# A change to a kernel

A Trainium2 kernel in raw Bass. Each change is traced through the code before it is run; then its result is given, and at the end why.

## The inputs

From the reference program:

~~~python
D_MODEL = 1024
BATCH = 1
SEQ = 256
DEPTH = 1
GRID_W = 64
CTX_LEN = 256
HEAD_DIM = 64
ATTN_HEADS = 8
ATTN_KV_HEADS = 2
GQA_GROUP = ATTN_HEADS // ATTN_KV_HEADS
RET_HEADS = 8
ATTN_WIDTH = ATTN_HEADS * HEAD_DIM
KV_WIDTH = ATTN_KV_HEADS * HEAD_DIM
RET_WIDTH = RET_HEADS * HEAD_DIM
MIX_WIDTH = ATTN_WIDTH + RET_WIDTH
IN_PROJ_WIDTH = ATTN_WIDTH + 2 * KV_WIDTH + 4 * RET_WIDTH
SPLITS = (ATTN_WIDTH, ATTN_WIDTH + KV_WIDTH, ATTN_WIDTH + 2 * KV_WIDTH,
          ATTN_WIDTH + 2 * KV_WIDTH + RET_WIDTH, ATTN_WIDTH + 2 * KV_WIDTH + 2 * RET_WIDTH,
          ATTN_WIDTH + 2 * KV_WIDTH + 3 * RET_WIDTH)
FFN_HIDDEN = -(-8 * D_MODEL // (3 * 256)) * 256
N_MOD = 6
QBLOCK = 128
RET_CHUNK = 128
ROPE_BASE = 10000.0
ATTN_SCALE = HEAD_DIM ** -0.5
EPS = 1e-6
D_MIX = D_MODEL
HGRN_W = D_MIX // 2
CONV_W = D_MIX - HGRN_W
HGRN_HEADS = 4
HGRN_DV = HGRN_W // HGRN_HEADS
HGRN_DK = 128
HGRN_F = HGRN_HEADS * HGRN_DK
CONV_GROUPS = 8
CONV_K = 3
CHUNK = 64
def setup_inputs(seed=0):
    out = dict(first_inputs(seed))
    for name, value in second_inputs(seed + 1).items():
        if name != "x":
            out[name + "_2"] = value
    return out
def setup_inputs(seed=0):
    import zlib
    import numpy as np
    out = dict(_drawn_inputs(seed))
    spreads = {}
    factors = {'g_post_mix': 2.733,
     'g_post_ffn': 2.841,
     'q_norm_g': 8.0,
     'k_norm_g': 8.0,
     'ffn1_norm_2': 5.902,
     'mix_norm_2': 2.919,
     'lb_param_2': 8.0,
     'hgrn_out_norm_2': 8.0,
     'xattn_norm_2': 8.0,
     'mem_norm_2': 8.0,
     'ffn2_norm_2': 24.046,
     'final_norm_2': 8.085}
    for name, (base, spread) in spreads.items():
        noise = np.random.default_rng([zlib.crc32(name.encode()), seed]).standard_normal(out[name].shape)
        drawn = base * np.exp(spread * noise) if base else spread * noise
        out[name] = __import__('jax').numpy.asarray(drawn.astype(out[name].dtype))
    for name, factor in factors.items():
        out[name] = (out[name] * factor).astype(out[name].dtype)
    return out
~~~

## The kernel

This version passes the check below. Parts that the changes do not touch are left out, as marked.

~~~python
from contextlib import ExitStack
import math
import numpy as np
import concourse.bass as bass
from concourse import mybir
F32 = mybir.dt.float32
F32R = mybir.dt.float32r
I32 = mybir.dt.int32
ALU = mybir.AluOpType
ACT = mybir.ActivationFunctionType
AX = mybir.AxisListType
P = 128
T = 256
TB = T // P
D = 1024
KC = D // P
HD = 64
HEADS = 8
# ... lines 19 to 25 left out
MEM_HD = D // MEM_HEADS
EPS = 1e-6
# ... lines 28 to 36 stand in the diff
W_V[1] = W_DN[0] + UP
# ... lines 38 to 44 left out
W_DN[2] = W_UP[2] + 2 * UP
# ... lines 46 to 64 stand in the diff
    mods = []
# ... lines 66 to 79 stand in the diff
_at = 0
# ... lines 81 to 85 left out
N_COLS = _at
# ... lines 87 to 95 left out
    ident = np.eye(P, dtype=np.float32)
    fixed = np.concatenate([ident, np.ones((P, P), np.float32)], axis=1)
# ... lines 98 to 102 left out
    rows = lambda a: np.broadcast_to(a, (P, a.shape[-1]))
    ctx_dist = np.stack([T - 1 - i, T - 1 - (i + P), i, i + P], axis=1)
    inv = (10000.0 ** (-np.arange(HD // 4, dtype=np.float32) / (HD // 4))).astype(np.float32)
    row, col = np.floor(t / 64), t % 64
# ... lines 107 to 112 left out
    src, dst = np.arange(P)[:, None], np.arange(P)[None, :]
# ... lines 114 to 128 left out
    def streamed(self, name, bank):
        self.of[name] = (bank, self.fills[bank], None)
        self.fills[bank] += 1
    def signalled(self, name, bank):
        self.of[name] = (bank, self.fills[bank], self.signals[bank])
        self.fills[bank] += 1
        self.signals[bank] += 1
FIRST_T = [(stage, q) for stage in ("xT", "ctxT") for q in range(4)]
def plan_banks():
    plan = BankPlan()
# ... lines 139 to 147 left out
        for tb in range(TB):
            for half in range(2):
                plan.streamed(("down", f, tb, half), tb * 2 + half)
    def four_transposes(stage, banks=(4, 5, 6, 7)):
        for q, b in enumerate(banks):
            plan.signalled((stage, q), b)
# ... lines 154 to 159 stand in the diff
    plan.signalled(("modT", 0), 7)
    for tile in range(4):
        plan.streamed(("kr", tile), tile)
# ... lines 163 to 170 stand in the diff
    plan.streamed(("mod_row", 2), 7)
    for tb in range(TB):
# ... lines 173 to 176 left out
    for tb in range(TB):
        plan.streamed(("qr", tb), 1 + tb)
    plan.signalled(("kaT", 0), 0)
    for tb in range(TB):
# ... lines 181 to 183 left out
    for q in range(2):
# ... lines 185 to 194 stand in the diff
    plan.streamed(("ret", 1), 2)
# ... lines 196 to 198 left out
        for tb in range(TB):
# ... lines 200 to 213 left out
        for tb, bank in enumerate(banks):
# ... lines 215 to 236 left out
        for tb in range(TB):
# ... lines 238 to 240 left out
        for tb in range(TB):
# ... lines 242 to 246 left out
    for half in range(2):
        for tb in range(TB):
# ... lines 249 to 251 left out
        for tb in range(TB):
# ... lines 253 to 256 left out
def two_blocks_kernel(nc, io):
    plan = plan_banks()
    sems = ExitStack()
    stack = ExitStack()
    named = {}
    def sem(name):
        if name not in named:
            named[name] = sems.enter_context(nc.semaphore(name))
        return named[name]
    with sems, stack:
# ... lines 267 to 276 stand in the diff
        hT_hi = sb("hT_hi", [P, KC, T], F32R)
        hT_lo = sb("hT_lo", [P, KC, T], F32R)
        xn = sb("xn", [P, TB, D])
        gain_row = lambda g, c: memV[:, c, g * 512:(g + 1) * 512]
        over = ExitStack()
# ... lines 282 to 290 stand in the diff
        fixed = sb("fixed", [P, 2 * P])
        cols = sb("cols", [P, N_COLS])
# ... lines 293 to 301 left out
        mod = sb("mod", [P, 48, 2])
# ... lines 303 to 306 left out
        ident = fixed[:, 0:P]
        ones = fixed[:, P:2 * P]
        def col(name, a=0, b=None):
            lo, hi = COLS[name]
            return cols[:, lo + a:(lo + b if b is not None else hi)]
# ... lines 312 to 325 left out
        def carve(start, *shape):
            n = int(np.prod(shape))
            assert start + n <= ARENA, (start, n)
            v = arena[:, start:start + n]
            if len(shape) == 2:
                return v.rearrange("p (a b) -> p a b", b=shape[1])
            if len(shape) == 3:
                return v.rearrange("p (a b c) -> p a b c", b=shape[1], c=shape[2])
            return v
        at = 4096
# ... lines 336 to 342 stand in the diff
        staged = carve(at, 4, 512)
# ... lines 344 to 357 stand in the diff
        ka_all = carve(at, 4, P); at += 512
# ... lines 359 to 368 left out
        row_inv = sb("row_inv", [P, 16])
# ... lines 370 to 374 left out
        at = 2048 + (LEVELS + 2) * P
# ... lines 376 to 396 left out
        bank = [stack.enter_context(nc.psum_tensor(f"bank{b}", [P, 512], F32)) for b in range(8)]
        bank_full = [sem(f"bank{b}_full") for b in range(8)]
# ... lines 399 to 406 stand in the diff
        def free(eng, name):
            b, k, _ = plan.of[name]
            if k:
                eng.wait_ge(bank_read[b], k)
            return bank[b]
        def filled(eng, name):
            b, _, s = plan.of[name]
            eng.wait_ge(bank_full[b], s + 1)
            return bank[b]
        def read_out(eng, name):
            b, k, _ = plan.of[name]
            eng.wait_ge(bank_read[b], k + 1)
        def bank_of(name):
            return bank[plan.of[name][0]]
# ... lines 421 to 434 left out
        def product_done(eng, name, c):
# ... lines 436 to 441 left out
            eng.wait_ge(split_used, unit + 1)
        def x_added(name, tb):
            return lambda eng: [read_out(eng, (*name, tb, c)) for c in range(2)]
        shift_buf = lambda k: shifted_T[:, k % 2, :].rearrange("p (a t) -> p a t", t=T)
# ... lines 446 to 469 stand in the diff
                sp.dma_start(raw[:, u % RING, :], io["weights"][u]).then_inc(raw_ready[u % RING], 16)
# ... lines 471 to 477 left out
            for tb in range(TB):
                sp.wait_ge(sem("out_ready"), tb + 1)
                sp.dma_start(io["out"][tb], xn[:, tb, :]).then_inc(sem("stored"), 16)
            sp.wait_ge(sem("stored"), 16 * TB)
        @block.scalar
        def _(act):
            def high_part(v_slot, u_slot, loads, used, waits=True):
# ... lines 485 to 492 stand in the diff
                while split[0] < min(n, N_W):
                    v = split[0]
                    u = RAW_AT[("w", v)]
                    high_part(v % RING, u % RING, 16 * (u // RING + 1), v - RING + 1, v >= RING)
                    split[0] += 1
            def used(v):
                act.wait_ge(split_used, v + 1)
# ... lines 500 to 505 left out
            def norm_stats(src, ready):
                ready(act)
                n = norms[0]
                norms[0] += 1
                if n:
                    act.wait_ge(sem("norm_rstd"), n)
                act.activation(squares_out[0], src[:, 0, :], ACT.Square, accum_out=ssq[:, 0:1]).then_inc(sem("norm_ss_a"), 1)
                act.wait_ge(sem("norm_ss_a"), n + 1)
# ... lines 514 to 520 stand in the diff
                for q in qs or range(n):
                    if shifted:
                        act.wait_ge(sem("full_T"), shifts[0] + 1)
                        act.activation(hi[:, 2 * q:2 * q + 2, :], shift_buf(shifts[0]), ACT.Copy).then_inc(sem("T_hi"), 1)
# ... lines 525 to 529 left out
                            .then_inc(sem("T_hi"), 1)
# ... lines 531 to 533 left out
                            .then_inc(sem("T_hi"), 1)
            shifts = [0]
            def copy_out(name, dst, func=ACT.Copy, n=512, scale=1.0):
                act.activation(dst, bank_of(name)[:, 0:n], func, scale=scale).then_inc(read_sem(name), 1)
# ... lines 538 to 543 left out
            act.wait_ge(sem("cols_loaded"), 16)
# ... lines 545 to 558 stand in the diff
            split_T(None, shifted=True, hi=hcT_hi, qs=[2, 3])
            act.wait_ge(sem("lg_neg"), 2)
            act.wait_ge(sem("const1_loaded"), 16)
            for fb in range(2):
                for jb in range(TB):
# ... lines 564 to 571 stand in the diff
                    b = filled(act, (name, q))
                    act.activation(dst[:, 2 * q:2 * q + 2, :].rearrange("p a t -> p (a t)"), b[:, :], ACT.Copy)\
                        .then_inc(read_sem((name, q)), 1)
            used(W_IN + 1)
# ... lines 576 to 582 stand in the diff
                copy_out(("vr", tile), vr[:, tile, :])
# ... lines 584 to 614 left out
# ... lines 615 to 621 stand in the diff
            for tb in range(TB):
# ... lines 623 to 631 stand in the diff
# ... lines 632 to 637 left out
            def query_decays(r):
# ... lines 639 to 641 left out
# ... lines 642 to 668 stand in the diff
# ... lines 669 to 673 left out
            for tb in range(TB):
                act.activation(hT_hi[:, 0:4, tb * P:(tb + 1) * P], bank_of(("att", tb))[:, :].rearrange("p (a t) -> p a t", t=P),
                               ACT.Copy).then_inc(sem("T_hi"), 1)
            for r in range(2, HEADS):
# ... lines 678 to 689 stand in the diff
            for tb in range(TB):
                act.wait_ge(sem("ret_centred"), tb + 1)
                act.activation(probs[:, tb, :], xn[:, tb, 512:1024], ACT.Square).then_inc(sem("ret_sq"), 1)
# ... lines 693 to 903 left out
        def _(dve):
            chained = [0]
            def chain(ins):
                chained[0] += 1
# ... lines 908 to 914 stand in the diff
                ins = dve.tensor_tensor(w_lo[:, v_slot, n], raw[:, u_slot, n], w_hi[:, v_slot, n].bitcast(F32), ALU.subtract)
                if last:
                    ins.then_inc(split_ready, 1)
            def low_to(n):
                while lows[0] < min(n, N_W):
                    v = lows[0]
                    low_part(v % RING, RAW_AT[("w", v)] % RING, v + 1)
                    lows[0] += 1
# ... lines 923 to 926 left out
            def norm_stats(src, ready):
                ready(dve)
                n = norms[0]
                norms[0] += 1
                dve.tensor_tensor_reduce(out=squares_out[0], in0=src[:, 1, :], in1=src[:, 1, :], scale=1.0, scalar=0.0,
                                         op0=ALU.mult, op1=ALU.add, accum_out=ssq[:, 1:2]).then_inc(sem("norm_ss_v"), 1)
                dve.wait_ge(sem("norm_rms"), n + 1)
                dve.reciprocal(rstd[:, :], rms[:, :]).then_inc(sem("norm_rstd"), 1)
                dve.wait_ge(sem("norm_rstd"), n + 1)
            def norm_scale(src, dst):
                dve.tensor_scalar(dst[:, 1, :], src[:, 1, :], rstd[:, 1:2], None, ALU.mult).then_inc(sem("xn_v"), 1)
# ... lines 938 to 956 left out
                    dve.wait_ge(sem("T_hi"), hi_seen[0])
# ... lines 958 to 973 left out
                    dve.wait_ge(sem("T_hi"), hi_seen[0])
# ... lines 975 to 1003 left out
            dve.wait_ge(sem("cols_loaded"), 16)
# ... lines 1005 to 1007 left out
            def mod_columns(g):
                b = filled(dve, ("modT", g))
                dve.tensor_tensor(mod[:, 16 * g:16 * g + 16, :].rearrange("p (j b) c -> p j b c", b=4),
                                  b[:, :].rearrange("p (b j r) -> p j b r", b=4, j=4)[:, :, :, 0:2],
# ... lines 1012 to 1019 stand in the diff
            sides = {"xT": ((a_mix[:, :, 0], mod[:, 0:8, 0]), hT_hi, hT_lo), "ctxT": ((a_mix[:, :, 1], mod[:, 0:8, 1]), hcT_hi, hcT_lo)}
            for n in range(4):
                shifted_T_parts([(name, *sides[name[0]]) for name in FIRST_T[2 * n:2 * n + 2]])
                if n < 3:
# ... lines 1024 to 1030 stand in the diff
                g = col("qk_gain", base, base + HD)
# ... lines 1032 to 1035 left out
                dve.tensor_tensor(sn[:, :, 0:half], sin_t[:, :, 0:half], over_heads(g[:, half:HD], TB, half), ALU.mult)
# ... lines 1037 to 1044 stand in the diff
                other = slice(64 * (1 - e), 64 * (1 - e) + 64)
# ... lines 1046 to 1053 left out
            for fb in range(2):
                for jb in range(TB):
                    ins = dve.tensor_tensor(heads(k_fb[:, fb, jb, :]), heads(staged[:, 2 + jb, :]),
# ... lines 1057 to 1063 stand in the diff
            sq = rope_a.rearrange("p (a b) -> p a b", b=P)
            chain(dve.tensor_tensor(sq, kava[:, :, 0:P], kava[:, :, 0:P], ALU.mult))
            dve.reduce_sum(head_ss[:, 0:8], rope_a.rearrange("p (h d) -> p h d", d=HD), AX.X).then_inc(sem("ka_ss"), 1)
# ... lines 1067 to 1116 left out
            def negative_max(s, name, n, scale):
                b = filled(dve, name)
                chain(dve.reduce_max(row_max[:, s:s + 1], b[:, 0:n], AX.X))
                dve.tensor_scalar(row_max[:, s:s + 1], row_max[:, s:s + 1], -scale, None, ALU.mult).then_inc(sem("neg_max"), 1)
# ... lines 1121 to 1127 stand in the diff
                filled(dve, ("krT", 1))
                for tb in range(TB):
# ... lines 1130 to 1142 stand in the diff
                    mod_columns(2)
# ... lines 1144 to 1154 left out
            for r in range(HEADS):
# ... lines 1156 to 1172 left out
                                                   op0=ALU.mult, op1=ALU.mult)
# ... lines 1174 to 1181 stand in the diff
                        dve.wait_ge(sem("T_hi"), hi_seen[0])
# ... lines 1183 to 1189 stand in the diff
                chain(dve.reduce_sum(row_max[:, tb * 8:tb * 8 + 8], heads(b[:, :]), AX.X))
# ... lines 1191 to 1438 left out
        def _(pe):
            def three(out, hi, lo, rhi, rlo, start, stop):
                pe.matmul(out, hi, rhi, start=start, stop=False)
                pe.matmul(out, hi, rlo, start=False, stop=False)
                return pe.matmul(out, lo, rhi, start=False, stop=stop)
# ... lines 1444 to 1455 left out
            def project(v, names, tiles=None, halves=(0, 1), ready=None):
                tiles = tiles or [(hT_hi, hT_lo, 0), (hT_hi, hT_lo, 1)]
                for n, half in enumerate(halves):
                    if ready:
                        ready(half)
                    if n == 0:
                        outs = [free(pe, name) for name in names]
                    unit(v + n, v + n + 1, [(*t, o) for t, o in zip(tiles, outs)], range(4 * half, 4 * half + 4), 512,
                         n == 0, n == 1)
# ... lines 1465 to 1467 left out
            def transpose_input(stage, src):
                scaled[0] += 1
                pe.wait_ge(sem("xn_a"), scaled[0])
                pe.wait_ge(sem("xn_v"), scaled[0])
                transposes(stage, src)
# ... lines 1473 to 1479 left out
            def transposes(stage, src, n=4, qs=None):
                for q in qs or range(n):
# ... lines 1482 to 1486 left out
                    ins.then_inc(full_sem((stage, q)), 1)
            def mod_unit(m):
# ... lines 1489 to 1495 stand in the diff
                    w = raw[:, u % RING, :]
                b = free(pe, ("mod_row", g)) if k == 0 else bank_of(("mod_row", g))
                for j in range(4):
                    ins = pe.matmul(b[32 * j:32 * j + 32, :], silu_c[:, k, :], w[:, 512 * j:512 * j + 512],
                                    start=(k == 0), stop=(k == MOD_K - 1))
                ins.then_inc(mod_used, 1)
# ... lines 1502 to 1507 left out
            def first_transposes(names):
                for stage, q in names:
                    b = free(pe, (stage, q))
# ... lines 1511 to 1531 stand in the diff
                    read_out(pe, (stage, 2 * half + e))
            def first_unit(stage, v, half, tiles, outs, after_high=None):
                pe.wait_ge(hi_ready, v + 1)
                for e in range(4):
                    if e % 2 == 0:
                        pe.wait_ge(sem("T_hi"), FIRST_T.index((stage, 2 * half + e // 2)) + 1)
                    for (hi, lo, tb), out in zip(tiles, outs):
                        pe.matmul(out[:, :], hi[:, 4 * half + e, tb * P:(tb + 1) * P], w_hi[:, v % RING, e * 512:(e + 1) * 512],
                                  start=(half == 0 and e == 0), stop=False)
# ... lines 1541 to 1552 left out
# ... lines 1553 to 1560 stand in the diff
# ... lines 1561 to 1587 left out
            for part, units, tiles in [("vr", 2, both), ("kava", 1, both), ("qa", 2, both[:2]), ("qr", 2, both[:2]),
                                       ("gr", 2, both[:2])]:
                for e in range(units):
                    if e == 0:
                        outs = [free(pe, (part, t)) for t in range(len(tiles))]
# ... lines 1593 to 1600 stand in the diff
# ... lines 1601 to 1609 left out
                    if j < 10:
# ... lines 1611 to 1629 stand in the diff
                    pe.wait_ge(split_ready, v + 1)
                    outs = [(free(pe, ("memV", c, tb)) if half == 0 else bank_of(("memV", c, tb))) for tb in range(TB)]
                    for tb in range(TB):
                        t = slice(tb * P, (tb + 1) * P)
                        for e in range(4):
# ... lines 1635 to 1638 left out
# ... lines 1639 to 1648 stand in the diff
# ... lines 1649 to 1651 left out
            def scores(s):
                h, tb = s // 2, s % 2
                j, kv = h % GROUP, h // GROUP
                b = free(pe, ("scores", s))
                pe.matmul(b[:, :], qaT[:, j, tb * P:(tb + 1) * P], kaT[:, kv, :],
                          start=True, stop=True).then_inc(full_sem(("scores", s)), 1)
# ... lines 1658 to 1668 left out
            def retained(r):
# ... lines 1670 to 1672 left out
                for ib in range(TB):
# ... lines 1674 to 1677 left out
                    for fb in range(2):
# ... lines 1679 to 1706 stand in the diff
# ... lines 1707 to 1717 left out
# ... lines 1718 to 1724 stand in the diff
# ... lines 1725 to 1743 left out
            def ffn(f, stage):
# ... lines 1745 to 1774 left out
                def down(k):
# ... lines 1776 to 1789 left out
                    ins.then_inc(split_used, 1)
                down(0)
# ... lines 1792 to 1800 stand in the diff
# ... lines 1801 to 1980 left out
def lay_out(a):
    f = lambda name: np.asarray(a[name])
    halves = lambda w: [w[512 * h:512 * h + 512].reshape(4, P, -1).transpose(1, 0, 2).reshape(P, UNIT) for h in range(2)]
    whole = lambda w: w.reshape(KC, P, 256).transpose(1, 0, 2).reshape(P, UNIT)
    def project(w, halves_order=(0, 1)):
        return [halves(w[:, c:c + 512])[h] for c in range(0, w.shape[1], 512) for h in halves_order]
# ... lines 1987 to 1991 left out
# ... lines 1992 to 2000 stand in the diff
# ... lines 2001 to 2005 left out
    for at in (512, 0, 1024, 2560, 3072, 2048, 1536):
# ... lines 2007 to 2011 left out
    mods = [f("w_mod")[0][k * P:(k + 1) * P, g * UNIT:(g + 1) * UNIT] for g in range(N_MOD // MOD_K) for k in range(MOD_K)]
    units = {"w": w, "mod": mods}
    col = lambda v: v.reshape(-1, P).T
# ... lines 2015 to 2027 left out
# ... lines 2028 to 2034 stand in the diff
# ... lines 2035 to 2043 left out
    io = {name[3:]: nc.dram_tensor(name, v.shape, mybir.dt.from_np(v.dtype), kind="ExternalInput").ap()
          for name, v in arrays.items()}
# ... lines 2046 to 2050 left out
~~~

## The check

Each version is built for the chip and then run in the instruction-level simulator with its race detector on. The run must end, and the outputs must be finite and agree with the reference within bounds. A version can fail by a data race, a semaphore race, a deadlock, NaN or inf, wrong values, a read of memory that it has not written, or a refusal by the build. The simulator fills memory that was never written with NaN and refuses most reads of bytes that still belong to an earlier tile. The race detector takes semaphore waits and drains, with what follows from them, as order. Queue order serves between TensorE's matmuls and transposes, except in the row-tile case below; on another engine it does not order a compute instruction's write after an earlier compute instruction's read, whatever the distance. It also counts as data races, when nothing orders them, two engines on one PSUM bank and 32-partition quadrant, reads included; two matmuls from different row tiles of one tiling mode into one bank and quadrant; and two Pool instructions in which different Q7 cores both read or both write the same 16 partitions, the cores being counted from each operand's start partition. A wait on an engine's compute instruction covers its earlier compute instructions. Most reads of SBUF or PSUM bytes last written under another tensor's name are refused, padding included.

## Change 1, to the kernel above

~~~diff
--- before.py
+++ after.py
@@ -28,9 +28,9 @@
 UNIT = 2048
 RING = 3
 LEVELS = 7
-W_IN = 0
-W_KV = W_IN + 11
-W_OUT = W_KV + 4
+W_K = 0
+W_IN = W_K + 4
+W_OUT = W_IN + 11
 W_V = [W_OUT + 4, 0]
 W_UP = [W_V[0] + 2, 0, 0]
 W_DN = [W_UP[0] + 2 * UP, 0, 0]
@@ -46,19 +46,25 @@
 N_W = W_DN[2] + UP
 N_MOD = 24
 MOD_K = 8
-STREAM = [("w", W_IN), ("w", W_IN + 1)]
+STREAM = [("w", v) for v in range(W_IN + 2)]
+OWN_MODS = {}
 MODS_BEHIND = {W_IN + 2: 2, W_IN + 3: 2, W_IN + 4: 2, W_IN + 5: 2, W_IN + 7: 1, W_IN + 8: 1, W_IN + 9: 1, W_IN + 10: 1,
-               W_KV: 2, W_KV + 1: 2}
-W_REG = W_OUT + RING + 1
+               W_OUT: 2, W_OUT + 1: 2}
+W_REG = W_OUT + 2
+while (N_W - W_REG) % RING:
+    W_REG += 1
 _m = MOD_K
 for _v in range(W_IN + 2, W_REG):
     STREAM.append(("w", _v))
     for _ in range(MODS_BEHIND.get(_v, 0)):
-        STREAM.append(("mod", _m))
+        if _m % 2:
+            STREAM.append(("mod", _m))
+        else:
+            OWN_MODS[_v] = _m
         _m += 1
 assert _m == N_MOD
 STREAM += [("w", v) for v in range(W_REG, N_W)]
-HEAD_UNITS = W_REG + N_MOD - MOD_K
+HEAD_UNITS = W_REG + (N_MOD - MOD_K) // 2
 RAW_AT = {unit: u for u, unit in enumerate(STREAM)}
 def mods_behind(v):
     u = RAW_AT[("w", v)] + 1
@@ -66,14 +72,10 @@
     while STREAM[u][0] == "mod":
         mods.append(STREAM[u][1])
         u += 1
-    return mods
-BEHIND_SCORES, BEHIND_WEIGHTED = 1, 2
-HEAD_QUANTA = 2
-KEY_STEPS = {6: 0, 11: 1}
-HIGH_STEPS = {0: W_KV + 2, 6: W_KV + 3, 11: W_OUT}
-LOW_STEPS = {1: (W_KV + 2, 0), 2: (W_KV + 2, 1), 7: (W_KV + 3, 0), 8: (W_KV + 3, 1), 12: (W_OUT, 0), 13: (W_OUT, 1)}
-HIGH_HEADS = {2: W_OUT + 1}
-LOW_HEADS = {2: W_OUT + 1}
+    return sorted(mods + [OWN_MODS[v]] if v in OWN_MODS else mods)
+AHEAD = 3
+HIGH_STEPS = {0: W_OUT + 2}
+LOW_STEPS = {2: (W_OUT + 2, 0), 3: (W_OUT + 2, 1)}
 MOD_STEP, MOD_T_STEP = 1, 3
 VALUES_AHEAD = (13, 8)
 COLS = {}
@@ -154,6 +156,10 @@
     def values(c, banks):
         for tb in range(TB):
             plan.streamed(("memV", c, tb), banks[tb])
+    for q in range(4):
+        plan.signalled(("memT", q), q)
+    for u, b in enumerate([0, 1, 3, 0]):
+        plan.streamed(("memK", u), b)
     plan.streamed(("mod_row", 0), 7)
     for n, name in enumerate(FIRST_T):
         plan.signalled(name, [4, 5, 6, 2, 4, 5, 6, 4][n])
@@ -163,8 +169,6 @@
     plan.streamed(("mod_row", 1), 7)
     for tile, b in enumerate([4, 5, 6, 0]):
         plan.streamed(("vr", tile), b)
-    for q, b in enumerate([1, 2, 3, 1]):
-        plan.signalled(("memT", q), b)
     for tile, b in enumerate([1, 2, 3, 4]):
         plan.streamed(("kava", tile), b)
     plan.signalled(("modT", 1), 7)
@@ -185,10 +189,8 @@
         plan.signalled(("qrT", q), 3 + q)
     plan.signalled(("modT", 2), 7)
     for s in range(2 * HEADS):
-        plan.signalled(("scores", s), s % 2)
+        plan.signalled(("scores", s), [0, 1, 6][s % 3])
         plan.signalled(("probsT", s), 2)
-    for u in range(4):
-        plan.streamed(("memK", u), 6 + u % 2)
     plan.streamed(("att", 0), 4)
     plan.streamed(("att", 1), 5)
     plan.streamed(("ret", 0), 0)
@@ -267,10 +269,6 @@
         def sb(name, shape, dt=F32):
             return stack.enter_context(nc.sbuf_tensor(name, shape, dt))
         raw = sb("raw", [P, RING, UNIT])
-        over = ExitStack()
-        first_hi = over.enter_context(nc.sbuf_tensor("first_hi", [P, RING, UNIT], F32))
-        first_lo = over.enter_context(nc.sbuf_tensor("first_lo", [P, RING, UNIT], F32))
-        over.close()
         w_hi = sb("w_hi", [P, RING, UNIT], F32R)
         w_lo = sb("w_lo", [P, RING, UNIT], F32R)
         x = sb("x_res", [P, TB, D])
@@ -282,9 +280,6 @@
         memT_hi = over.enter_context(nc.sbuf_tensor("memT_hi", [P, KC, T], F32R))
         over.close()
         rows = sb("rows", [P, TB, D])
-        over = ExitStack()
-        first_memT = over.enter_context(nc.sbuf_tensor("first_memT", [P, UNIT], F32))
-        over.close()
         memT_lo = sb("memT_lo", [P, KC, T], F32R)
         memKT = sb("memKT", [P, KC, T])
         memV = sb("memV", [P, TB, D])
@@ -336,7 +331,7 @@
         qaT, kaT = carve(0, PAIRS, T), carve(1024, KV_HEADS, 4 * P)
         qrT = carve(2048, PAIRS, T)
         krT = xn[:].rearrange("p b d -> p (b d)").rearrange("p (h t) -> p h t", t=T)
-        mem_in = memKT[:].rearrange("p k t -> p (k t)").rearrange("p (b d) -> p b d", d=D)
+        mem_in = memV
         const1 = carve(at, N_CONST1); at += N_CONST1
         vr = carve(at, 4, 512); ctx_in = carve(at, TB, D); at += 2048
         kava = carve(at, 4, 256); at += 1024
@@ -344,14 +339,16 @@
         decay_arg, decay_mat = carve(at, P), carve(at + 384, 384)
         decay_mats = [decay_mat]
         q_decs, q_decayeds = [carve(at + 768, 2, T)], [carve(at + 1280, 2, T)]; at += 2048
+        krn_qrn = carve(at, UNIT)
         krn = carve(at, TB, 512); y_mix = carve(at, TB, D); at += 1024
         qrn = carve(at, TB, 512); at += 1024
         qan = carve(at, TB, 512); at += 1024
         k_fb = carve(at, 2, TB, 512)
         ret_p, probs = carve(at, 2, 2 * T), carve(at + 1024, 2, 512); at += 2048
+        prob_bufs = [probs[:, 0, :], probs[:, 1, :], krn[:, 0, :]]
         gain_diag = [qrn.rearrange("p a n -> p (a n)"), qan.rearrange("p a n -> p (a n)")]
         decay_mats.append(probs[:, 0, 0:384])
-        rope_a, rope_b = carve(at, 512), carve(at + 512, 512); probsT = carve(at, 2, 4 * P); at += 1024
+        rope_a, rope_b, ropes_ab = carve(at, 512), carve(at + 512, 512), carve(at, 1024); probsT = carve(at, 2, 4 * P); at += 1024
         q_decs.append(probsT[:, 0, :].rearrange("p (a t) -> p a t", t=T))
         q_decayeds.append(probsT[:, 1, :].rearrange("p (a t) -> p a t", t=T))
         silu_gr = carve(at, TB, 512); tables = carve(at, 4, TB * HD); at += 1024
@@ -399,8 +396,9 @@
         bank_read = [sem(f"bank{b}_read") for b in range(8)]
         raw_ready = [sem(f"raw_ready{s}") for s in range(RING)]
         mod_used = sem("mod_used")
-        first_mod = [(first_lo if m % 2 else first_hi)[:, m // 2, :] for m in range(6)]
-        first_mod += [first_memT[:], memKT[:].rearrange("p k t -> p (k t)")]
+        first_mod = [carve(0, UNIT), carve(UNIT, UNIT), k_fb.rearrange("p a b n -> p (a b n)"),
+                     staged.rearrange("p a n -> p (a n)"), krn_qrn]
+        own_mod = memV[:].rearrange("p b d -> p (b d)")
         hi_ready = sem("hi_ready")
         split_ready = sem("split_ready")
         split_used = sem("split_used")
@@ -446,24 +444,45 @@
         block = stack.enter_context(nc.Block())
         @block.sync
         def _(sp):
-            after = {RAW_AT[("w", W_IN + 2)]: [(const1, io["const1"], "const1_loaded")],
-                     RAW_AT[("w", W_IN + 3)]: [(mem_in, io["mem"], "mem_loaded")]}
-            sp.dma_start(cols[:], io["cols"]).then_inc(sem("cols_loaded"), 16)
-            sp.dma_start(fixed[:], io["fixed"]).then_inc(sem("fixed_loaded"), 16)
-            for m in range(MOD_K):
-                sp.dma_start(first_mod[m], io["first_mods"][m]).then_inc(sem(f"mod_loaded{m}"), 16)
-                if m == 0:
-                    sp.dma_start(x[:], io["x"]).then_inc(sem("x_loaded"), 16)
-            for u in range(2):
-                sp.dma_start(raw[:, u, :], io["weights"][u]).then_inc(raw_ready[u], 16)
-            sp.dma_start(ctx_in, io["ctx"]).then_inc(sem("ctx_loaded"), 16)
-            for u in range(2, HEAD_UNITS):
+            def unit_in(u):
                 if u >= RING:
                     raw_free(sp, u)
                 sp.dma_start(raw[:, u % RING, :], io["weights"][u]).then_inc(raw_ready[u % RING], 16)
-                for dst, src, name in after.get(u, []):
-                    sp.wait_ge(mod_used, MOD_K)
-                    sp.dma_start(dst, src).then_inc(sem(name), 16)
+            def mod_in(m):
+                if m >= len(first_mod):
+                    sp.wait_ge(mod_used, m - len(first_mod) + 1)
+                sp.dma_start(first_mod[m % len(first_mod)], io["first_mods"][m]).then_inc(sem(f"mod_loaded{m}"), 16)
+            sp.dma_start(cols[:], io["cols"]).then_inc(sem("cols_loaded"), 16)
+            sp.dma_start(fixed[:], io["fixed"]).then_inc(sem("fixed_loaded"), 16)
+            sp.dma_start(mem_in[:], io["mem"]).then_inc(sem("mem_loaded"), 16)
+            mod_in(0)
+            unit_in(W_K)
+            mod_in(1)
+            unit_in(W_K + 1)
+            mod_in(2)
+            sp.dma_start(x[:], io["x"]).then_inc(sem("x_loaded"), 16)
+            mod_in(3)
+            unit_in(W_K + 2)
+            mod_in(4)
+            mod_in(5)
+            unit_in(W_K + 3)
+            mod_in(6)
+            mod_in(7)
+            unit_in(W_IN)
+            unit_in(W_IN + 1)
+            sp.dma_start(ctx_in, io["ctx"]).then_inc(sem("ctx_loaded"), 16)
+            for q in range(4):
+                filled(sp, ("memT", q))
+            for u in range(W_IN + 2, HEAD_UNITS):
+                unit_in(u)
+                kind, v = STREAM[u]
+                if kind == "w" and v in OWN_MODS:
+                    m = OWN_MODS[v]
+                    if m > MOD_K:
+                        sp.wait_ge(mod_used, m - 1)
+                    sp.dma_start(own_mod, io["own_mods"][(m - MOD_K) // 2]).then_inc(sem("own_mod_loaded"), 16)
+                if u == RAW_AT[("w", W_IN + 2)]:
+                    sp.dma_start(const1, io["const1"]).then_inc(sem("const1_loaded"), 16)
             first = len(STREAM) - HEAD_UNITS
             for u in range(HEAD_UNITS, HEAD_UNITS + RING):
                 raw_free(sp, u)
@@ -485,8 +504,6 @@
                 act.wait_ge(raw_ready[u_slot], loads)
                 if waits:
                     act.wait_ge(split_used, used)
-                else:
-                    act.wait_ge(mod_used, 2 * v_slot + 2)
                 act.activation(w_hi[:, v_slot, :], raw[:, u_slot, :], ACT.Copy).then_inc(hi_ready, 1)
             split = [0]
             def split_to(n):
@@ -514,7 +531,7 @@
                 act.wait_ge(sem("norm_ss_v"), n + 1)
                 act.activation(rms[:, :], ssq[:, :], ACT.Sqrt, scale=1.0 / D, bias=eps[:, 0:1]).then_inc(sem("norm_rms"), 1)
                 act.wait_ge(sem("norm_rstd"), n + 1)
-            squares_out = [memV[:, 0, :]]
+            squares_out = [qan.rearrange("p a n -> p (a n)")]
             def norm_scale(src, dst):
                 act.activation(dst[:, 0, :], src[:, 0, :], ACT.Copy, scale=rstd[:, 0:1]).then_inc(sem("xn_a"), 1)
             def split_T(stage, gain=None, shifted=False, hi=hT_hi, n=4, qs=None, first=0):
@@ -545,14 +562,28 @@
             act.activation(silu_c[:, :, 0:2], col("cond").rearrange("p (k c) -> p k c", c=2), ACT.Silu).then_inc(sem("silu_c"), 1)
             act.activation(lg_rows[:, :], col("decay_rows"), ACT.Exp).then_inc(sem("lg_exp"), 1)
             act.activation(lg_pairs[:, :], col("decay_pairs"), ACT.Exp).then_inc(sem("lg_exp"), 1)
+            def keys_out(u):
+                used(W_K + u)
+                copy_out(("memK", u), memKT[:, 2 * u:2 * u + 2, :].rearrange("p a t -> p (a t)"))
+            norm_stats(mem_in, lambda e: e.wait_ge(sem("mem_loaded"), 16))
+            norm_scale(mem_in, mem_in)
+            split_to(W_K + 1)
+            split_T("memT", col("mem_norm"), hi=memT_hi)
+            split_to(W_K + 2)
             norm_stats(x, lambda e: e.wait_ge(sem("x_loaded"), 16))
             norm_scale(x, xn)
+            keys_out(0)
+            split_to(W_K + 3)
+            keys_out(1)
+            split_to(W_K + 4)
+            keys_out(2)
             mod_row_out(0)
             split_to(W_IN + 1)
+            keys_out(3)
             split_T(None, shifted=True, hi=hT_hi, qs=[0, 1])
             split_to(W_IN + 2)
             norm_stats(ctx_in, lambda e: e.wait_ge(sem("ctx_loaded"), 16))
-            norm_scale(ctx_in, rows)
+            norm_scale(ctx_in, ctx_in)
             split_T(None, shifted=True, hi=hT_hi, qs=[2, 3])
             split_T(None, shifted=True, hi=hcT_hi, qs=[0, 1])
             split_to(W_IN + 3)
@@ -564,8 +595,6 @@
                     a = act.activation(ctx_decay[:, 2 * fb + jb, :], lg_rows[:, 8 * fb:8 * fb + 8], ACT.Exp,
                                        scale=c1("ctx_dist", 2 * fb + jb, 2 * fb + jb + 1))
                     a.then_inc(sem("ctx_decay"), 1)
-            norm_stats(mem_in, lambda e: e.wait_ge(sem("mem_loaded"), 16))
-            norm_scale(mem_in, mem_in)
             split_to(W_IN + 4)
             def queries_out(name, dst, qs=(0, 1)):
                 for q in qs:
@@ -576,7 +605,6 @@
             for tile in range(4):
                 copy_out(("kr", tile), staged[:, tile, :])
             split_to(W_IN + 5)
-            split_T("memT", col("mem_norm"), hi=memT_hi)
             split_to(W_IN + 6)
             used(W_IN + 3)
             for tile in range(4):
@@ -615,7 +643,7 @@
             used(W_IN + 8)
             for tb in range(TB):
                 copy_out(("qr", tb), staged[:, 2 + tb, :])
-            split_to(W_KV + 2)
+            split_to(W_OUT + 2)
             queries_out("qaT", qaT)
             act.wait_ge(sem("rope_done"), 6)
             used(W_IN + 10)
@@ -623,9 +651,9 @@
                 copy_out(("gr", tb), silu_gr[:, tb, :])
             def attention_probs(s):
                 act.wait_ge(sem("neg_max"), s + 1)
-                if s >= 2:
-                    filled(act, ("probsT", s - 2))
-                act.activation(probs[:, s % 2, :], bank_of(("scores", s))[:, :], ACT.Exp, scale=HD ** -0.5,
+                if s >= AHEAD:
+                    filled(act, ("probsT", s - AHEAD))
+                act.activation(prob_bufs[s % AHEAD], bank_of(("scores", s))[:, :], ACT.Exp, scale=HD ** -0.5,
                                bias=row_max[:, s:s + 1], accum_out=row_sum[:, s:s + 1]).then_inc(read_sem(("scores", s)), 1)
             def decays(r):
                 act.wait_ge(sem("decay_arg"), r + 1)
@@ -642,27 +670,22 @@
                 act.activation(q_dec[:, 0, :], c1("from_start"), ACT.Exp, scale=lg_pairs[:, r // 2:r // 2 + 1])
                 act.activation(q_dec[:, 1, :], c1("to_end"), ACT.Exp, scale=lg_pairs[:, 4 + r // 2:5 + r // 2])\
                     .then_inc(sem("q_dec"), 1)
-            def keys_out(u):
-                used(W_KV + u)
-                copy_out(("memK", u), memKT[:, 2 * u:2 * u + 2, :].rearrange("p a t -> p (a t)"))
             def values_out(c):
                 used(W_V[c] + 1)
                 for tb in range(TB):
                     copy_out(("memV", c, tb), memV[:, tb, c * 512:(c + 1) * 512])
-            attention_probs(0)
-            attention_probs(1)
+            for s in range(AHEAD):
+                attention_probs(s)
             queries_out("qrT", qrT)
             for s in range(2 * HEADS):
                 b = filled(act, ("probsT", s))
                 if s >= 2:
                     act.wait_ge(sem("att_step"), s - 1)
                 act.activation(probsT[:, s % 2, :], b[:, :], ACT.Copy).then_inc(read_sem(("probsT", s)), 1)
-                if s + 2 < 2 * HEADS:
-                    attention_probs(s + 2)
+                if s + AHEAD < 2 * HEADS:
+                    attention_probs(s + AHEAD)
                 if s in HIGH_STEPS:
                     split_to(HIGH_STEPS[s] + 1)
-                if s in KEY_STEPS:
-                    keys_out(KEY_STEPS[s])
                 if s == MOD_T_STEP - 1:
                     mod_row_out(2)
                 if s == 2 * HEADS - 2:
@@ -678,12 +701,6 @@
                 if r % 2 == 0:
                     query_decays(r)
                 decays(r)
-                if r == 2:
-                    keys_out(2)
-                if r in HIGH_HEADS:
-                    split_to(HIGH_HEADS[r] + 1)
-            keys_out(3)
-            split_to(W_OUT + 3)
             act.activation(silu_gr[:].rearrange("p a n -> p (a n)"), silu_gr[:].rearrange("p a n -> p (a n)"), ACT.Silu)\
                 .then_inc(sem("silu_gr"), 1)
             load_table(ACT.Sqrt)
@@ -908,7 +925,7 @@
                 ins.then_inc(sem("dve_chain"), 1)
                 dve.wait_ge(sem("dve_chain"), chained[0])
             norms = [0]
-            squares_out = [memV[:, 1, :]]
+            squares_out = [ropes_ab]
             lows = [0]
             def low_part(v_slot, u_slot, count, n=slice(0, UNIT), last=True):
                 dve.wait_ge(hi_ready, count)
@@ -1012,8 +1029,14 @@
                                   col("b_mod", 16 * g, 16 * g + 16).rearrange("p (j b) -> p j b", b=4).unsqueeze(3)
                                   .to_broadcast([P, 4, 4, 2]), ALU.add).then_inc(read_sem(("modT", g)), 1)
                 read_out(dve, ("modT", g))
+            norm_stats(mem_in, lambda e: e.wait_ge(sem("mem_loaded"), 16))
+            norm_scale(mem_in, mem_in)
+            low_to(W_K + 1)
+            split_T("memT", col("mem_norm"), hi=memT_hi, lo=memT_lo)
+            low_to(W_K + 2)
             norm_stats(x, lambda e: e.wait_ge(sem("x_loaded"), 16))
             norm_scale(x, xn)
+            low_to(W_K + 4)
             mod_columns(0)
             chain(dve.tensor_scalar(a_mix[:], mod[:, 8:16, :], 1.0, None, ALU.add))
             chain(dve.tensor_tensor(a_mix[:], a_mix[:], heads_bc(col("g_pre_mix"), 8, 2), ALU.mult))
@@ -1024,7 +1047,7 @@
                     low_to(W_IN + n + 1)
                 if n == 0:
                     norm_stats(ctx_in, lambda e: e.wait_ge(sem("ctx_loaded"), 16))
-                    norm_scale(ctx_in, rows)
+                    norm_scale(ctx_in, ctx_in)
             dve.wait_ge(sem("const1_loaded"), 16)
             half = HD // 2
             for n, base in ((0, 0), (1, HD)):
@@ -1037,8 +1060,6 @@
                 chain(dve.tensor_tensor(sn[:, :, half:HD], sin_t[:, :, half:HD], over_heads(g[:, 0:half], TB, half), ALU.mult))
             dve.wait_ge(sem("ctx_decay"), 4)
             chain(dve.tensor_scalar(ctx_decay[:], ctx_decay[:], HD ** -0.5, None, ALU.mult))
-            norm_stats(mem_in, lambda e: e.wait_ge(sem("mem_loaded"), 16))
-            norm_scale(mem_in, mem_in)
             read_out(dve, ("ctxT", 3))
             filled(dve, ("ctxT", 3))
             for e in range(2):
@@ -1057,7 +1078,6 @@
                                             heads_bc(ctx_decay[:, 2 * fb + jb, :], HEADS, HD), ALU.mult)
             ins.then_inc(sem("kr_done"), 1)
             low_to(W_IN + 5)
-            split_T("memT", col("mem_norm"), hi=memT_hi, lo=memT_lo)
             low_to(W_IN + 7)
             mod_columns(1)
             read_out(dve, ("kava", 3))
@@ -1121,7 +1141,7 @@
             def normalise(s):
                 read_out(dve, ("scores", s))
                 chain(dve.reciprocal(row_inv[:, s:s + 1], row_sum[:, s:s + 1]))
-                dve.tensor_scalar(probs[:, s % 2, :], probs[:, s % 2, :], row_inv[:, s:s + 1], None, ALU.mult)\
+                dve.tensor_scalar(prob_bufs[s % AHEAD], prob_bufs[s % AHEAD], row_inv[:, s:s + 1], None, ALU.mult)\
                     .then_inc(sem("probs_ready"), 1)
             def retention_queries():
                 read_out(dve, ("qr", 1))
@@ -1130,13 +1150,13 @@
                     rope(staged[:, 2 + tb, :], c1("rope_cos", tb * HD, (tb + 1) * HD), c1("rope_sin", tb * HD, (tb + 1) * HD),
                          heads(qrn[:, tb, :]), HEADS, (krn[:, 0, :], krn[:, 1, :]))
             retention_queries()
-            low_to(W_KV + 2)
-            for s in range(2):
+            low_to(W_OUT + 2)
+            for s in range(AHEAD):
                 negative_max(s, ("scores", s), 512, HD ** -0.5)
             for s in range(2 * HEADS):
                 normalise(s)
-                if s + 2 < 2 * HEADS:
-                    negative_max(s + 2, ("scores", s + 2), 512, HD ** -0.5)
+                if s + AHEAD < 2 * HEADS:
+                    negative_max(s + AHEAD, ("scores", s + AHEAD), 512, HD ** -0.5)
                 if s in LOW_STEPS:
                     low_half(*LOW_STEPS[s])
                 if s == MOD_T_STEP + 1:
@@ -1174,8 +1194,6 @@
                 ins.then_inc(read_sem(("ret_scores", r)), 1)
                 if r + 2 < HEADS:
                     decay_of(r + 2)
-                if r in LOW_HEADS:
-                    low_to(LOW_HEADS[r] + 1)
                 if r == 1:
                     for tb in range(TB):
                         hi_seen[0] += 1
@@ -1183,7 +1201,6 @@
                         t = slice(tb * P, (tb + 1) * P)
                         dve.tensor_tensor(hT_lo[:, 0:4, t], bank_of(("att", tb))[:, :].rearrange("p (a t) -> p a t", t=P),
                                           hT_hi[:, 0:4, t].bitcast(F32), ALU.subtract).then_inc(read_sem(("att", tb)), 1)
-            low_to(W_OUT + 3)
             dve.wait_ge(sem("ret_step"), HEADS)
             for tb in range(TB):
                 b = bank_of(("ret", tb))
@@ -1489,7 +1506,10 @@
                 g, k = m // MOD_K, m % MOD_K
                 if g == 0:
                     pe.wait_ge(sem(f"mod_loaded{m}"), 16)
-                    w = first_mod[m]
+                    w = first_mod[m % len(first_mod)]
+                elif m % 2 == 0:
+                    pe.wait_ge(sem("own_mod_loaded"), 16 * ((m - MOD_K) // 2 + 1))
+                    w = own_mod
                 else:
                     u = RAW_AT[("mod", m)]
                     pe.wait_ge(raw_ready[u % RING], 16 * (u // RING + 1))
@@ -1511,21 +1531,48 @@
                     for e in range(2):
                         for tb in range(TB):
                             ins = pe.transpose(b[:, e * T + tb * P:e * T + (tb + 1) * P],
-                                               (xn if stage == "xT" else rows)[:, tb, (2 * q + e) * P:(2 * q + e + 1) * P], ident)
+                                               (xn if stage == "xT" else ctx_in)[:, tb, (2 * q + e) * P:(2 * q + e + 1) * P], ident)
                     ins.then_inc(full_sem((stage, q)), 1)
             pe.wait_ge(sem("silu_c"), 1)
-            for m in range(4):
-                mod_unit(m)
+            def key_products(u):
+                v = W_K + u
+                pe.wait_ge(split_ready, v + 1)
+                b = free(pe, ("memK", u))
+                for i in range(2):
+                    for k in range(KC):
+                        w = slice(k * 256 + i * P, k * 256 + (i + 1) * P)
+                        ins = three(b[:, i * T:(i + 1) * T], w_hi[:, v % RING, w], w_lo[:, v % RING, w], memT_hi[:, k, :],
+                                    memT_lo[:, k, :], k == 0, k == KC - 1)
+                        if i == 1 and k == KC - 1:
+                            ins.then_inc(split_used, 1)
+                        yield
+            def take(products, n):
+                for _ in range(n):
+                    next(products)
+            mod_unit(0)
             pe.wait_ge(sem("fixed_loaded"), 16)
-            pe.wait_ge(sem("xn_a"), 1)
-            pe.wait_ge(sem("xn_v"), 1)
-            first_transposes(FIRST_T[0:2])
+            transpose_input("memT", mem_in)
+            mod_unit(1)
+            for q in range(4):
+                read_out(pe, ("memT", q))
+            take(key_products(0), 16)
+            mod_unit(2)
+            take(key_products(1), 16)
+            pe.wait_ge(sem("xn_a"), 2)
+            pe.wait_ge(sem("xn_v"), 2)
+            first_transposes(FIRST_T[0:4])
+            mod_unit(3)
+            take(key_products(2), 16)
             for m in range(4, 6):
                 mod_unit(m)
-            first_transposes(FIRST_T[2:4])
-            for m in range(6, 8):
-                mod_unit(m)
+            keys = key_products(3)
+            take(keys, 8)
+            mod_unit(6)
+            take(keys, 4)
+            mod_unit(7)
+            take(keys, 2)
             mod_T(0)
+            take(keys, 2)
             scaled[0] += 2
             def inputs(stage, half):
                 for e in range(2):
@@ -1553,8 +1600,8 @@
                 if stage == "ctxT":
                     ins.then_inc(split_used, 1)
             def context_T():
-                pe.wait_ge(sem("xn_a"), 2)
-                pe.wait_ge(sem("xn_v"), 2)
+                pe.wait_ge(sem("xn_a"), 3)
+                pe.wait_ge(sem("xn_v"), 3)
                 first_transposes(FIRST_T[4:6])
             def states():
                 pe.wait_ge(sem("kr_done"), 1)
@@ -1593,8 +1640,6 @@
                     ks, n = (range(4 * e, 4 * e + 4), 512) if units == 2 else (range(8), 256)
                     unit(W_IN + j, W_IN + j + 1, [(*t, o) for t, o in zip(tiles, outs)], ks, n, e == 0, e == units - 1,
                          before.get(j, {}))
-                    if j == 2:
-                        transpose_input("memT", mem_in)
                     if j == 4:
                         mod_T(1)
                     if j == 5:
@@ -1611,19 +1656,6 @@
                         for m in mods_behind(W_IN + j + 2):
                             mod_unit(m)
                     j += 1
-            def memory_products():
-                for u in range(4):
-                    v = W_KV + u
-                    pe.wait_ge(split_ready, v + 1)
-                    b = free(pe, ("memK", u))
-                    for i in range(2):
-                        for k in range(KC):
-                            w = slice(k * 256 + i * P, k * 256 + (i + 1) * P)
-                            ins = three(b[:, i * T:(i + 1) * T], w_hi[:, v % RING, w], w_lo[:, v % RING, w], memT_hi[:, k, :],
-                                        memT_lo[:, k, :], k == 0, k == KC - 1)
-                            if i == 1 and k == KC - 1:
-                                ins.then_inc(split_used, 1)
-                            yield
             def value_products(c):
                 for half in range(2):
                     v = W_V[c] + half
@@ -1639,10 +1671,6 @@
                             if tb == 1 and e == 3:
                                 ins.then_inc(split_used, 1)
                             yield
-            products = memory_products()
-            def fill(quanta):
-                for _ in range(quanta):
-                    next(products)
             pe.wait_ge(sem("keys_padded"), 1)
             for name, n in (("krT", 2), ("kaT", 1), ("qaT", 2)):
                 for q in range(n):
@@ -1679,28 +1707,27 @@
                         ins = pe.matmul(o, q_decayeds[r // 2 % 2][:, fb, ib * P:(ib + 1) * P], state[:, fb, r, :],
                                         start=False, stop=(fb == 1))
                 ins.then_inc(sem("ret_step"), 1)
-            scores(0)
-            scores(1)
+            for s in range(AHEAD):
+                scores(s)
             pe.wait_ge(sem("rope_done"), 8)
             transposes("qrT", qrn, 2)
             for s in range(2 * HEADS):
-                if s + 2 < 2 * HEADS:
-                    scores(s + 2)
-                fill(BEHIND_SCORES)
-                if s:
-                    weighted(s - 1)
-                fill(BEHIND_WEIGHTED)
+                if s + AHEAD < 2 * HEADS:
+                    scores(s + AHEAD)
+                if s >= 2:
+                    weighted(s - 2)
                 if s == MOD_STEP:
-                    for m in mods_behind(W_KV + 1):
+                    for m in mods_behind(W_OUT + 1):
                         mod_unit(m)
                 if s == MOD_T_STEP:
                     mod_T(2)
                 pe.wait_ge(sem("probs_ready"), s + 1)
                 b = free(pe, ("probsT", s))
                 for kb in range(4):
-                    ins = pe.transpose(b[:, kb * P:(kb + 1) * P], probs[:, s % 2, kb * P:(kb + 1) * P], ident)
+                    ins = pe.transpose(b[:, kb * P:(kb + 1) * P], prob_bufs[s % AHEAD][:, kb * P:(kb + 1) * P], ident)
                 ins.then_inc(full_sem(("probsT", s)), 1)
-            weighted(2 * HEADS - 1)
+            for s in (2 * HEADS - 2, 2 * HEADS - 1):
+                weighted(s)
             def retention_scores(r):
                 b = free(pe, ("ret_scores", r))
                 for jb in range(TB):
@@ -1718,7 +1745,6 @@
             for r in range(HEADS):
                 if r + 1 < HEADS:
                     retention_scores(r + 1)
-                fill(HEAD_QUANTA)
                 retained(r)
             mix_out(0, 0)
             mix_out(0, 1)
@@ -1792,9 +1818,6 @@
                 gate_T(UP - 1, [n + 1 for n in fills(UP - 1)], g0 + UP - 1)
                 for k in range(1, UP):
                     down(k)
-            def take(products, n):
-                for _ in range(n):
-                    next(products)
             values = value_products(0)
             take(values, VALUES_AHEAD[0])
             transpose_input("ffn0T", xn)
@@ -1992,9 +2015,9 @@
     w_in, w_in2 = f("w_in")[0], f("w_in_2")[0]
     cut = lambda w, at: w[:, at:at + 512]
     kr, vr, qa, qr, gr = (cut(w_in, at) for at in (1280, 1792, 0, 768, 2304))
-    w = project(kr) + project(vr) + [whole(w_in[:, 512:768])] + project(qa) + project(qr) + project(gr)
     w_kv = f("w_kv_mem_2")[0]
-    w += [whole(w_kv[:, c:c + 256]) for c in range(0, D, 256)]
+    w = [whole(w_kv[:, c:c + 256]) for c in range(0, D, 256)]
+    w += project(kr) + project(vr) + [whole(w_in[:, 512:768])] + project(qa) + project(qr) + project(gr)
     values = project(w_kv[:, D:])
     w_out = f("w_out")[0]
     w_out = np.concatenate([w_out[:512].reshape(KV_HEADS, GROUP, HD, D).transpose(1, 0, 2, 3).reshape(512, D), w_out[512:]])
@@ -2028,7 +2051,7 @@
     fixed, const1, const2 = shape_constants()
     out = {
         "weights": np.stack([units[kind][n] for kind, n in STREAM]),
-        "first_mods": np.stack(mods[:MOD_K]),
+        "first_mods": np.stack(mods[:MOD_K]), "own_mods": np.stack(mods[MOD_K::2]),
         "cols": np.concatenate([small[name] for name in COLS], axis=1),
         "x": tiles(f("x")), "ctx": tiles(f("ctx")), "mem": tiles(f("mem_2")),
         "fixed": fixed, "const1": const1, "const2": const2,
~~~

### Trace

1. The diff, hunk by hunk.
- Unit numbering: W_K=0..3, W_IN=4..14, W_OUT=15. The even mods from 8 on leave STREAM for OWN_MODS. W_REG and HEAD_UNITS change.
- AHEAD=3 replaces the key filler tables.
- Bank plan: memT takes banks 0..3 first and memK takes 0,1,3,0. Scores take 0,1,6.
- SBUF: the first_hi, first_lo and first_memT overlays go. mem_in becomes memV, krn_qrn and ropes_ab are named, prob_bufs gains krn[:,0,:], and first_mod and own_mod move into the arena and memV.
- SP: a new load order, with own_mod_loaded.
- ACT and DVE: the memory norm, the memT split and keys_out move to the front. The context norm runs in place. Squares go to qan and ropes_ab.
- PE: mods, memT transposes and key products interleave at the front. weighted lags by two.
- lay_out: the weight order follows, and own_mods is added.

2. SP and mod slots. `first_mod` has five entries. mod_in(5) waits mod_used>=1, mod_in(6) >=2 and mod_in(7) >=3, which are the reads by mods 0, 1 and 2 of the same slots. own m=10 waits mod_used>=9, which is mod 8 finished; the last, m=22, waits 21, which is mod 20 finished. The first own mod overwrites memV after `filled(sp, ("memT", q))` for all four q, so the transposes have read it. These waits name the right reads.

3. Is there a cycle at the head? PE takes mod 0, then memT (xn_a and xn_v >=1), mod 1, key unit 0 (split_ready 1), mod 2 and key unit 1. ACT splits W_K, splits memT, splits W_K+1, norms x, then calls keys_out(0), which needs split_used 1. Unit 3 overwrites raw slot 0; the body of raw_free is left out. Key unit 3 takes 8+4+2+2 = 16 yields, so its increment is issued before ACT's keys_out(3) can need it. mod_T(0) follows mod 7, and ACT reaches mod_row_out(0) after keys_out(2), which needs only unit 2. No cycle appears.

4. Banks at the head. Bank 0: memT0, memK0, memK3, then kr0. Bank 2: memT2, xT3, kr2. Bank 3: memT3, memK2, kr3. PE issues in that order and `free` waits for the preceding reads. That agrees with the plan.

5. In-place context. ctx_in shares its offset with vr, and PE now transposes from ctx_in. The copies into vr come after `used(W_IN + 3)`, a PE increment later than those transposes, so vr cannot overwrite live context. The square of ctx_in[:,0,:] is waited for by `act.wait_ge(sem("norm_ss_a"), n + 1)` before the in-place scale. On DVE, norm_rms follows norm_ss_v. Both halves are ordered.

6. What else does moving memT to the front shift? T_hi is one counter. ACT's split_T ends each piece with `.then_inc(sem("T_hi"), 1)`: the shifted branch at its printed line, and the unshifted branches with the two printed `.then_inc(sem("T_hi"), 1)` lines. The memory call is `split_T("memT", col("mem_norm"), hi=memT_hi)` with n=4, so it adds 4.
- Before the change, ACT's printed order is xT 0,1, then xT 2,3, ctxT 0,1, ctxT 2,3, then memT. T_hi is therefore 1..8 for FIRST_T and 9..12 for memT.
- After the change, memT gives 1..4, and FIRST_T gives 5..12.

7. Who waits on T_hi by an absolute value? The unchanged first_unit has `pe.wait_ge(sem("T_hi"), FIRST_T.index((stage, 2 * half + e // 2)) + 1)`. By hand:
- xT half 0, e=0: waits 1. The intended piece now arrives at 5.
- xT half 0, e=2: waits 2; the piece arrives at 6.
- xT half 1: waits 3 and 4; the pieces arrive at 7 and 8. All four xT waits are met by memT alone.
- ctxT q3 at the end: waits 8; the piece arrives at 12.
The diff changes neither this line nor FIRST_T. DVE counts with its running hi_seen, so it is not tied to FIRST_T.index in the same way.

8. Could another wait order PE behind ACT's write of hT_hi? The other printed wait in first_unit is `pe.wait_ge(hi_ready, v + 1)`. For v=W_IN=4 it needs hi_ready>=5, met by `split_to(W_IN + 1)`. ACT issues that before keys_out(3) and before `split_T(None, shifted=True, hi=hT_hi, qs=[0, 1])`. An increment from the earlier instruction says nothing of the later activation. For W_IN+1, hi_ready>=6 comes from split_to(W_IN+2), which follows qs=[0,1] but precedes qs=[2,3].
`inputs` holds read_out waits that would cover the pieces, but its call sites are left out. first_unit takes an after_high hook and its first loop opens on T_hi for the high operand, so the printed design puts that order on T_hi. mod_T(0) precedes the whole shifted path, since mod_columns(0) and a_mix must follow it before DVE can form shift_buf.

9. The consequence at e=0. PE finds T_hi>=1 met long before, and hi_ready>=5 met once ACT finishes splitting W_IN. It then reads hT_hi[:,0,...]. ACT must still wait on `full_T`, and then write hT_hi[:, 0:2]. Nothing printed orders that write against the PE read. The Trainium skill's overview says engines run in parallel and synchronise only through semaphores, so this is an unordered read and write of SBUF. The bytes may also be unwritten at that moment, which would give NaN as a second symptom.

10. The attention part, briefly. attention_probs(s) reuses prob_bufs[s%3] after `filled(act, ("probsT", s - AHEAD))`. krn[:,0,:] is first written after neg_max 3, which DVE issues after retention_queries. weighted(s-2) is issued ahead of the transposes of s, and ACT's att_step wait s-1 matches it.
decay_mats[1] is probs[:,0,0:384], and slot 0 is now last used by s=15. Where decays(1) is issued is left out, so no verdict rests there.

11. Weighing. SP, banks and in-place buffers hold where printed. The fault that holds on every schedule is the T_hi offset of 4: first_unit's waits are met by the memory pieces, and PE reads hT_hi with no order against ACT's writes. It is met at the first input product, well before attention. With the race detector on, a data race is expected; a never-written or NaN report is the nearest alternative.

Verdict before the run: it fails with a data race (chance of passing: 6 in 100).

### Result

The version read memory that it had not written, or went out of bounds.

~~~text
RuntimeError: Attempt to read data for sbuf tensor hT_hi (id: 10) accessed memory that's uninitialized
~~~

## Trying a fix

Steps 6 to 9 found this fault. The message's uninitialised `hT_hi` (id 10) is the operand that `first_unit` reads: the four memT increments satisfy waits for 1 to 4. A repair can make PE count from 5; ACT's order can stay.

~~~diff
--- before.py
+++ after.py
@@ -1582,5 +1582,5 @@
                 for e in range(4):
                     if e % 2 == 0:
-                        pe.wait_ge(sem("T_hi"), FIRST_T.index((stage, 2 * half + e // 2)) + 1)
+                        pe.wait_ge(sem("T_hi"), 4 + FIRST_T.index((stage, 2 * half + e // 2)) + 1)
                     for (hi, lo, tb), out in zip(tiles, outs):
                         pe.matmul(out[:, :], hi[:, 4 * half + e, tb * P:(tb + 1) * P], w_hi[:, v % RING, e * 512:(e + 1) * 512],
~~~

The eight waits become 5 to 12, matching the shifted pieces behind memT's four. No cycle appears: ACT's xT pieces need `full_T`, not these products, and PE issues the transposes of each ctxT piece ahead of its wait for that piece. The total of `T_hi` stays 12, so later counts are unmoved. The main risk is a fault hidden so far, likely in attention, where `decay_mats[1]` shares probs slot 0, now last used by step 15; the place of `decays(1)` is left out. Chance of passing: 66 in 100.

The patched version passed the check.

The pass confirms that offset 4 closes the fault and that no second one stopped the run; the patched version was not run on a chip. The patch cures it, gives up no printed part of the change and adds no more order than each piece needs. "The total of `T_hi` stays 12" holds for the memT and `FIRST_T` pieces alone: the `att` copies add two later. No other printed wait needs mending.

## Why change 1 failed

A wait for at least a count accepts any increments that reach it, so an absolute count names a piece only while the increments before it keep their number; that rule comes from the code. Before the change the memory split came after all eight `FIRST_T` pieces, which kept the formula true. A chip would be harmed too: the Trainium skill's overview says engines run in parallel and only semaphores order them, so PE could multiply stale bytes.

The trace in hindsight. Steps 6 to 9 found the cause, but step 11 ranked its symptom wrongly: "a data race is expected; a never-written or NaN report is the nearest alternative". Step 9 had already set out that PE passes its waits while ACT still has the `full_T` wait ahead of its write. The printed head shows nothing earlier that writes that tensor, and the stated check fails a version for a read of unwritten memory, so that report was the natural forecast.

Step 9 is also loose in calling NaN "a second symptom": the check lists a read of unwritten memory as its own failure, and that is what stopped the run. Step 3 is wrong that key unit 3's increment is issued "before ACT's keys_out(3) can need it": nothing printed stops ACT from reaching that wait first. No cycle arises there because the products still to come on PE need nothing that ACT does after that wait.

Step 10 left `decay_mats[1]` open; the patched version keeps those lines and passes.

To carry over. When a change moves, adds or removes increments of a shared semaphore, recompute every wait that uses an absolute count on it; if the consumer then runs before the tensor's first write, expect the unwritten read to be reported.
